# A change to a kernel

A Trainium2 kernel in raw Bass. Each change is traced through the code before it is run; then its result is given, and at the end why.

## The inputs

From the reference program:

~~~python
D_MODEL = 2048
BATCH = 1
SEQ = 256
DEPTH = 1
D_MIX = D_MODEL
D_CONF = D_MIX // 2
D_SC = D_MIX - D_CONF
CONF_KERNEL = 31
SC_KERNEL = 3
D_IN_PROJ = 2 * D_CONF + 3 * D_SC
PEER_HEADS = 8
N_KEYS = 128
N_EXPERTS = N_KEYS * N_KEYS
D_KEY = 256
D_HALF = D_KEY // 2
TOPK_HALF = 16
TOPK = 16
TOKEN_BLOCK = 128
LN_EPS = 1e-5
DEEPNORM_ALPHA = (2.0 * DEPTH) ** 0.25
DEEPNORM_BETA = (8.0 * DEPTH) ** -0.25
kernel_name = 'hybrid_conformer_shortconv_peer_layer'
_drawn_inputs = setup_inputs
def setup_inputs(seed: int = 0) -> dict:
    key = jax.random.key(seed)
    ks = jax.random.split(key, 20)
    f32 = jnp.float32
    L = DEPTH
    def nrm(k, shape, scale):
        return jax.random.normal(k, shape, f32) * scale
    return {
        'x': jax.random.normal(ks[0], (BATCH, SEQ, D_MODEL), f32),
        'w_in': nrm(ks[1], (L, D_MODEL, D_IN_PROJ), D_MODEL ** -0.5),
        'b_in': nrm(ks[2], (L, D_IN_PROJ), 0.02),
        'conf_conv_w': nrm(ks[3], (L, CONF_KERNEL, D_CONF), CONF_KERNEL ** -0.5),
        'conf_conv_b': nrm(ks[4], (L, D_CONF), 0.02),
        'conf_ln_g': 1.0 + nrm(ks[5], (L, D_CONF), 0.02),
        'conf_ln_b': nrm(ks[6], (L, D_CONF), 0.02),
        'sc_conv_w': nrm(ks[7], (L, SC_KERNEL, D_SC), SC_KERNEL ** -0.5),
        'sc_conv_b': nrm(ks[8], (L, D_SC), 0.02),
        'w_out': nrm(ks[9], (L, D_MIX, D_MODEL), D_MIX ** -0.5 * DEEPNORM_BETA),
        'b_out': nrm(ks[10], (L, D_MODEL), 0.02),
        'ln1_g': 1.0 + nrm(ks[11], (L, D_MODEL), 0.02),
        'ln1_b': nrm(ks[12], (L, D_MODEL), 0.02),
        'w_q': nrm(ks[13], (L, D_MODEL, PEER_HEADS * D_KEY), D_MODEL ** -0.5),
        'sub_keys': nrm(ks[14], (L, PEER_HEADS, 2, N_KEYS, D_HALF), D_HALF ** -0.5),
        'peer_u': nrm(ks[15], (L, N_EXPERTS, D_MODEL), D_MODEL ** -0.5),
        'peer_v': nrm(ks[16], (L, N_EXPERTS, D_MODEL), DEEPNORM_BETA),
        'ln2_g': 1.0 + nrm(ks[17], (L, D_MODEL), 0.02),
        'ln2_b': nrm(ks[18], (L, D_MODEL), 0.02),
    }
def setup_inputs(seed=0):
    import zlib
    import numpy as np
    out = dict(_drawn_inputs(seed))
    spreads = {}
    factors = {'conf_ln_g': 2.901, 'conf_ln_b': 3.508, 'sc_conv_b': 2.734, 'ln2_g': 2.826, 'ln2_b': 2.842}
    for name, (base, spread) in spreads.items():
        noise = np.random.default_rng([zlib.crc32(name.encode()), seed]).standard_normal(out[name].shape)
        drawn = base * np.exp(spread * noise) if base else spread * noise
        out[name] = __import__('jax').numpy.asarray(drawn.astype(out[name].dtype))
    for name, factor in factors.items():
        out[name] = (out[name] * factor).astype(out[name].dtype)
    return out
~~~

## The kernel

This version passes the check below. Parts that the changes do not touch are left out, as marked.

~~~python
import concourse.bass as bass
from concourse import mybir
from contextlib import ExitStack
P = 128
T = 256
TB = T // P
D = 2048
KT = D // P
HALF = KT // 2
CONF_TILES = 8
SC_TILES = 8
TAPS = 31
SC_TAPS = 3
HEADS = 8
TOPK = 16
N_KEYS = 128
DCH = 512
NCH = D // DCH
GROUP = 4
GROUPS = N_KEYS // GROUP
BATCH = 8
INNER = 2
OUTER = BATCH // INNER
JOINED = 2
JCOLS = JOINED * DCH
NB = T // BATCH
PICKS = HEADS * TOPK
ROWS = 4
PICKS_IN = 8
PART_OF_TILE = 2
DUMP_ENDS = [16, 32, 48, 64, 80, 96, 112, 120, 124, N_KEYS]
DUMPS = len(DUMP_ENDS)
PARTS = 2
LOWER = 2.0 ** 11
EXPONENT = 0x7F800000
FRACTION = 0x007FFFFF
ONE = 0x3F800000
ALPHA = 2.0 ** 0.25
EPS = 1e-5
RAW = 4
SPLIT = 4
LEAD = 3
HLEAD = LEAD + 1
U_CONF = 0
U_SC = U_CONF + 2 * 2 * CONF_TILES
U_OUT = U_SC + 3 * 2 * SC_TILES
U_Q = U_OUT + NCH * HALF
U_UP = U_Q + 2 * 2 * HEADS
U_DOWN = U_UP + 2 * N_KEYS
U_END = U_DOWN + 2 * NCH * GROUPS
EXP_AT = 5
SEL_AT = 14
U_ROUTED = U_UP + 36
GATE0 = 18
GATE_STEP = 3
COEF0_AT = 122
X1_BACK_AT, LN2_AT, PIECE_STEP = 64, 112, 6
DUMP_TILES = [115, 116, 117, 118, 119, 120, 121, 123, 126]
LAST = 4
ORDER = [0, 2, 1, 3]
G_LAST = GROUPS - LAST
G_EARLY = 18
U_LAST = U_DOWN + 2 * NCH * G_LAST
def gate_tile(m):
    return GATE0 + GATE_STEP * m
def gated_tokens(c):
    return BATCH * len([m for m in range(NB) if gate_tile(m) <= c])
def coef_slot(g):
    return g % 2 if g <= G_LAST else 1 + g - G_LAST
def down_unit(g, j):
    if g < G_LAST:
        return U_DOWN + 2 * NCH * g + 2 * ORDER.index(j)
    return U_LAST + 2 * LAST * ORDER.index(j) + 2 * (g - G_LAST)
DOWN_ORDER = [(g, j, h) for g in range(G_LAST) for j in ORDER for h in range(2)] + \
    [(g, j, h) for j in ORDER for g in range(G_LAST, GROUPS) for h in range(2)]
def blocks_of(j):
    return [0] if j < JOINED else [0, 1]
# ... lines 78 to 81 left out
RAW_LATE = 3
RING = RAW + RAW_LATE
U_DEEP = U_DOWN + RAW
def raw_slot(u):
    return (u - U_DEEP) % RING if isinstance(u, int) and u >= U_DEEP else u % RAW
def raw_loads(u):
    before = U_DEEP // RAW if raw_slot(u) < RAW else 0
    return before + (u - U_DEEP) // RING + 1
def raw_before(u):
    if u < U_DEEP:
        return u - RAW
    if u - RING >= U_DEEP:
        return u - RING
    return u - RAW if raw_slot(u) < RAW else None
V_UNITS = 2 * JOINED * GROUPS
COPY0, COPY1 = 24, U_DOWN - 8
def pick_unit(k):
    return U_DOWN + 18 + (U_LAST - U_DOWN - 2) * k // PICKS
def acts_issued(k):
    return min(PICKS, 2 * PICKS_IN + max(0, k - ROWS + 1))
PC_B = 0
PC_CW = PC_B + 2 * CONF_TILES + 3 * SC_TILES
PC_CB = PC_CW + CONF_TILES * TAPS
PC_LG = PC_CB + CONF_TILES
PC_LB = PC_LG + CONF_TILES
PC_SW = PC_LB + CONF_TILES
PC_SB = PC_SW + SC_TILES * SC_TAPS
PC_END = PC_SB + SC_TILES
def build(nc, x_t, x_nat, w_in, w_out, w_q, u_w, v_w, params, sub_keys, b_out, ln1_g, ln1_b, ln2_g, ln2_b, out):
# ... lines 111 to 115 left out
    ALU = mybir.AluOpType
    ACT = mybir.ActivationFunctionType
    AX = mybir.AxisListType
    ds = bass.ds
    ctx = ExitStack()
    with ctx:
        def sb(name, shape, dt, where=ctx):
            return where.enter_context(nc.sbuf_tensor(name, shape, dt))
        def sem(name):
            return ctx.enter_context(nc.semaphore(name))
        raw = sb("raw", [P, RAW, HALF * P], f32)
        w_hi = [sb(f"w_hi{i}", [P, HALF * P], f32r) for i in range(SPLIT)]
        w_lo = [sb(f"w_lo{i}", [P, HALF * P], f32r) for i in range(SPLIT)]
# ... lines 129 to 132 left out
        def coefs(name, where):
            return [sb(f"{name}_{part}", [P, GROUP, T], f32r, where) for part in ("hi", "lo")]
# ... lines 135 to 137 left out
        row_late = sb("row_late", [P, JCOLS], f32, down0)
        down0.close()
        iota_t = sb("iota_t", [P, N_KEYS, INNER], f16)
        tab1 = sb("tab1", [P, T], f16)
        tab2 = sb("tab2", [P, T], f16)
        gate_p = sb("gate_p", [P, T], bf16)
        gate_t = sb("gate_t", [P, PARTS, T], f16)
        oh1 = sb("oh1", [P, OUTER, N_KEYS, INNER], bf16)
        gtmp = sb("gtmp", [P, N_KEYS, BATCH], f32)
        oh2g = sb("oh2g", [P, OUTER, PARTS, N_KEYS, INNER], f16)
        down1 = ExitStack()
        c_sets += [coefs("c1", down1)]
        raw_late = sb("raw_late", [P, RAW_LATE, HALF * P], f32, down1)
        rows = [sb(f"rows{i}", [P, JCOLS], f32, down1) for i in range(ROWS - 1)] + [row_late]
        down1.close()
        xt_hi = sb("xt_hi", [P, KT, T], f32r)
        xt_lo = sb("xt_lo", [P, KT, T], f32r)
        early = ExitStack()
        mix_hi = sb("mix_hi", [P, KT, T], f32r, early)
        mix_lo = sb("mix_lo", [P, KT, T], f32r, early)
        cacc = sb("cacc", [P, 2, CONF_TILES, T], f32, early)
        xt_raw = sb("xt_raw", [P, KT, T], f32, early)
        ln_g = xt_raw[:, 0:8, :].rearrange("p a b -> p (a b)")
        ln_b = xt_raw[:, 8:16, :].rearrange("p a b -> p (a b)")
        apad = sb("apad", [P, CONF_TILES, TAPS - 1 + T], f32, early)
        bo = sb("bo", [P, D], f32, early)
        prm = sb("prm", [P, PC_END], f32, early)
        scpad = sb("scpad", [P, SC_TAPS - 1 + T], f32, early)
        sct = sb("sct", [P, 2, T], f32, early)
        sig = sb("sig", [P, 2, T], f32, early)
        hval = sb("hval", [P, 2, T], f32, early)
        smix = sb("smix", [P, T], f32, early)
# ... lines 170 to 208 left out
        def raw_of(u):
            slot = raw_slot(u)
            return raw[:, slot, :] if slot < RAW else raw_late[:, slot - RAW, :]
        def parts_of(u):
            if isinstance(u, int) and u >= U_END - SPLIT:
                return tail_hi[u % SPLIT], tail_lo[u % SPLIT]
            return w_hi[u % SPLIT], w_lo[u % SPLIT]
# ... lines 216 to 219 left out
        x1_dram = nc.dram_tensor("x1_spill", [TB, P, D], f32, kind="Internal").ap()
        hid_dram = nc.dram_tensor("hid_spill", [P * N_KEYS * P, 1], f32, kind="Internal").ap()
        hid_tiles = hid_dram.rearrange("(p c t) o -> p c (t o)", c=N_KEYS, p=P, t=P)
        v_rows = nc.dram_tensor("v_rows", [N_KEYS * N_KEYS, JOINED * DCH], f32, kind="Internal").ap()
        v_rows_of = v_rows.rearrange("(p g e) (j c) -> p g e j c", p=P, e=2, c=DCH)
        psum = ctx.enter_context(nc.psum_tensor("psum", [P, 8, DCH], f32))
        bank = [psum[:, i, :] for i in range(8)]
# ... lines 227 to 234 left out
        def gate_part(w, e0, e1):
            return gate_psum[:, w, e0:e1, :]
        def tile_pair(c):
            return hid[:, c, :]
        y_banks = [[bank[6], bank[7]], [bank[4], bank[5]], [bank[1], bank[3]], [bank[0], bank[2]]]
        def x1_bank(b, d):
            return y_banks[d][b]
        def v_bank(j, b):
            return bank[2 + j if j < JOINED else 4 + 2 * (j - JOINED) + b]
        picked = psum[:, 0:JOINED, :].rearrange("p k c -> p (k c)")
        def x2_place(b, d):
            return picked[:, d * DCH:(d + 1) * DCH] if b and d < JOINED else v_bank(d, b)
        USED0, GLU0, S0, TAPS0 = 1, 2, 2, 1
# ... lines 248 to 250 left out
        used = sem("used")
# ... lines 252 to 286 left out
        x1hi_done = sem("x1hi_done")
        x1lo_done = sem("x1lo_done")
        x1_out = sem("x1_out")
        res_in = sem("res_in")
        keys_in = sem("keys_in")
        qt_done = sem("qt_done")
        s_ready = sem("s_ready")
        s_copied = sem("s_copied")
        rt = sem("rt")
        rt_exp_in = sem("rt_exp_in")
        rt_exp = sem("rt_exp")
        sel_done = sem("sel_done")
        sel_tr = sem("sel_tr")
        tabs_copied = sem("tabs_copied")
        tabs_done = sem("tabs_done")
        gelu_done = sem("gelu_done")
        hid_done = sem("hid_done")
        oh1_eq = sem("oh1_eq")
        oh1_done = sem("oh1_done")
        oh2_eq = sem("oh2_eq")
        oh2_done = sem("oh2_done")
        g_done = sem("g_done")
        g_copied = sem("g_copied")
        g_added = sem("g_added")
        g_folded = sem("g_folded")
        chi_done = sem("chi_done")
        clo_done = sem("clo_done")
        chi_late = sem("chi_late")
        clo_late = sem("clo_late")
        ln2_in = sem("ln2_in")
        ln2_rstd = sem("ln2_rstd")
# ... lines 318 to 339 left out
        PER_HEAD = 2 * 10 + 2 + 10
        def wait_lo(engine, u, slot_u):
            slot = slot_u % SPLIT
            engine.wait_ge(lo_done[slot], u - slot + SPLIT)
        def vector_takes(u):
            return u < U_Q or u >= U_ROUTED
        @block.sync
        def _(sp):
            def load(u, src):
                if u >= RAW:
                    before = raw_before(u)
                    if before is None:
                        sp.wait_ge(used, USED0 + U_DOWN)
                    else:
                        wait_lo(sp, before, before)
                sp.dma_start(raw_of(u), src).then_inc(raw_in[raw_slot(u)], 16)
            def load_x(c):
                sp.dma_start(xt_raw[:, 4 * c:4 * c + 4, :], x_t[:, 4 * c:4 * c + 4, :]).then_inc(xt_in[c], 16)
# ... lines 358 to 365 left out
            def copy_unit(n):
                g, j, h = n // (2 * JOINED), n // 2 % JOINED, n % 2
                sp.dma_start(v_rows_of[:, 2 * g + h, :, j, :],
                             v_w[2 * NCH * g + 2 * j + h].rearrange("p (e c) -> p e c", c=DCH))\
                    .then_inc(v_copied[n % 2], 16)
            def copies_by(u):
                return V_UNITS * min(max(u - COPY0, 0), COPY1 - COPY0) // (COPY1 - COPY0)
            def stream(src, base, first, end):
                for n in range(first, end):
                    u = base + n
                    load(u, src[n])
                    for m in range(copies_by(u), copies_by(u + 1)):
                        copy_unit(m)
# ... lines 379 to 386 left out
            for dst, src in ((ln_g, ln1_g), (ln_b, ln1_b)):
                sp.dma_start(dst, src.to_broadcast([P, D])).then_inc(ln1_in, 16)
            for n, half_unit in enumerate((0, 2, 1, 3)):
                load(U_Q + n, w_q[half_unit])
# ... lines 391 to 397 left out
            for n, (g, j, h) in enumerate(DOWN_ORDER):
# ... lines 399 to 405 left out
                if at == 0 and 0 <= i < TB * NCH:
                    sl = slice(i % NCH * DCH, (i % NCH + 1) * DCH)
                    sp.dma_start(res[:, i // NCH, sl], x1_dram[i // NCH, :, sl]).then_inc(res_in, 16)
                i, at = divmod(n - LN2_AT, PIECE_STEP)
                if at == 0 and 0 <= i < 2 * NCH:
                    sl = slice(i % NCH * DCH, (i % NCH + 1) * DCH)
                    dst, src = ((ln2g, ln2_g), (ln2b, ln2_b))[i // NCH]
                    sp.dma_start(dst[:, sl], src[:, sl].to_broadcast([P, DCH])).then_inc(ln2_in, 16)
                load(U_DOWN + n, v_w[2 * NCH * g + 2 * j + h])
            for n, (b, d) in enumerate(LN2_VECTOR):
# ... lines 416 to 420 left out
        def _(pool):
            nc.gpsimd.iota(iota[:, :], [[1, P]], base=0, channel_multiplier=0,
                           allow_small_or_imprecise_dtypes=True).then_inc(iota_done, 1)
            pool.wait_ge(iota_done, 1)
            nc.gpsimd.tensor_copy(iota_t[:, :, :], iota[:, :].unsqueeze(2).to_broadcast([P, P, INNER]))\
# ... lines 426 to 430 left out
            nc.gpsimd.iota(sp_tok[:, :], [[1, 1]], base=0, channel_multiplier=1,
                           allow_small_or_imprecise_dtypes=True).then_inc(tok_done, 1)
            pool.wait_ge(pool_done, 4)
            nc.gpsimd.affine_select(out=ident[:, :], in_=ident[:, :], compare_op=ALU.not_equal, fill=1.0,
                                    base=0, pattern=[[-1, P]], channel_multiplier=1).then_inc(pool_done, 1)
            def stream_rest(first, end):
                assert first % RAW == 0 and end % RAW == 0
                with pool.Fori(first // RAW, end // RAW) as i:
                    for s in range(RAW):
                        if not vector_takes(end - RAW + s):
                            pool.wait_ge(hi_done, RAW * i + s + 1)
                            nc.gpsimd.tensor_tensor(w_lo[s][:, :], raw[:, s, :], w_hi[s][:, :].bitcast(f32),
                                                    ALU.subtract).then_inc(lo_done[s], SPLIT)
            stream_rest(U_Q, U_UP)
            stream_rest(U_UP, U_ROUTED)
            def gather_rows(k):
                if k >= ROWS:
                    pool.wait_ge(picked_done, k - ROWS + 1)
                nc.gpsimd.indirect_dma_start(
                    rows[k % ROWS][:, :], None, v_rows,
                    bass.IndirectOffsetOnAxis(sp_idx[:, 1, k:k + 1], 0)).then_inc(rows_in[k % ROWS], 16)
            def gather_acts(first, end):
                for k in range(first, end):
                    nc.gpsimd.indirect_dma_start(
                        sp_coef[:, k:k + 1], None, hid_dram,
                        bass.IndirectOffsetOnAxis(sp_idx[:, 0, k:k + 1], 0)).then_inc(act_in[k // PICKS_IN], 16)
            pool.wait_ge(idx_done, 1)
            for done in v_copied:
                pool.wait_ge(done, 16 * V_UNITS // 2)
            pool.wait_ge(used, USED0 + U_DOWN)
            pool.wait_ge(g_folded, NB)
            for k in range(ROWS):
# ... lines 463 to 469 left out
            for n, (b, d) in enumerate(LN2_POOL):
                sl = slice(d * DCH, (d + 1) * DCH)
                pool.wait_ge(normed, 2 * n + 2)
                nc.gpsimd.tensor_tensor(res[:, b, sl], res[:, b, sl], ln2g[:, sl], ALU.mult).then_inc(pool_ln, 1)
                pool.wait_ge(pool_ln, n + 1)
                nc.gpsimd.tensor_tensor(res[:, b, sl], res[:, b, sl], ln2b[:, sl], ALU.add).then_inc(fin_pool, 1)
        @block.scalar
        def _(act):
            def hi(u, slot_u):
                if isinstance(u, int) and u >= U_DEEP:
                    act.wait_ge(raw_in[raw_slot(u)], 16 * raw_loads(u))
                else:
                    act.wait_ge(raw_in[slot_u % RAW], 16 // RAW * (u - slot_u % RAW) + 16)
                if isinstance(u, int) and u >= U_END - SPLIT:
                    act.wait_ge(clo_done, 23)
                    act.wait_ge(hid_out, 16 * DUMPS)
                elif not isinstance(u, int) or u >= SPLIT:
                    act.wait_ge(used, USED0 + u - (SPLIT - 1))
                nc.scalar.activation(parts_of(slot_u)[0][:, :], raw_of(slot_u), ACT.Copy).then_inc(hi_done, 1)
            def x_hi(c):
                act.wait_ge(xt_in[c], 16)
                nc.scalar.activation(xt_hi[:, 4 * c:4 * c + 4, :], xt_raw[:, 4 * c:4 * c + 4, :],
                                     ACT.Copy).then_inc(xhi_done, 1)
# ... lines 493 to 502 left out
            with act.Fori(0, CONF_TILES // 2) as i:
                for b in range(2):
                    u = U_CONF + 8 * i + 4 * b
                    t = 2 * i + b
                    for s in range(3):
                        hi(u + HLEAD + s, U_CONF + 4 * b + HLEAD + s)
                    act.wait_ge(used, USED0 + u + 4)
                    act.wait_ge(glu_done, GLU0 + t - 1)
                    nc.scalar.activation(sig[:, b, :], bank[2 + b][:, 0:T], ACT.Sigmoid,
# ... lines 512 to 515 left out
            with act.Fori(0, SC_TILES // 4) as i:
                for b in range(4):
                    u = U_SC + 24 * i + 6 * b
                    t = 4 * i + b
                    for s in range(2, 5):
                        hi(u + HLEAD + s, U_SC + 6 * b + HLEAD + s)
                    act.wait_ge(used, USED0 + u + 6)
                    act.wait_ge(s_done, S0 + t - 1)
                    nc.scalar.activation(hval[:, b % 2, :], bank[2 + b % 2][:, 0:T], ACT.Identity,
# ... lines 525 to 530 left out
            def stream_hi(first, n):
                for u in range(first, first + n):
                    hi(u, u)
# ... lines 534 to 562 left out
            def scores_out(t):
                act.wait_ge(s_ready, t + 1)
                nc.scalar.activation(s_all[:, t, :], bank[6 + t % 2][:, 0:T], ACT.Copy).then_inc(s_copied, 1)
            for t in range(2 * HEADS):
                u = U_Q + 2 * t
                hi(u + HLEAD, u + HLEAD)
                if t:
                    scores_out(t - 1)
                act.wait_ge(used, USED0 + (u + 2 if t else u + 3))
                if t >= 2:
                    act.wait_ge(s_ready, t - 1)
                nc.scalar.activation(q_t[t % 2][:, :], bank[4 + t % 2][:, 0:T], ACT.Copy).then_inc(qt_done, 1)
                hi(u + HLEAD + 1, u + HLEAD + 1)
            def gelu(c):
                n = gated_tokens(c)
                act.wait_ge(used, USED0 + U_UP + 2 * c + 2)
                if c == 0:
                    act.wait_ge(x1_out, 16)
                parts = []
                if n < T:
                    parts.append((hid[:, c, n:T], n, T))
                if n:
                    if c - 2 >= GATE0:
                        act.wait_ge(hid_done, c - 1 - GATE0)
                    parts.append((bank[6 + c % 2][:, 0:n], 0, n))
                for dst, t0, t1 in parts:
                    i = nc.scalar.activation(dst, bank[c % 2][:, t0:t1], ACT.Gelu)
                    i.then_inc(gelu_done, PART_OF_TILE // len(parts))
            def dump(n):
                c0, c1 = DUMP_ENDS[n - 1] if n else 0, DUMP_ENDS[n]
                act.wait_ge(g_folded, NB)
                if c1 > GATE0:
                    act.wait_ge(hid_done, c1 - GATE0)
                act.dma_start(hid_tiles[:, c0:c1, :], hid[:, c0:c1, P:T]).then_inc(hid_out, 16)
            def gates_out(m):
                e = gate_tile(m)
                act.wait_ge(g_done, m + 1)
                nc.scalar.activation(hid[:, e:N_KEYS, BATCH * m:BATCH * (m + 1)], gate_part(0, e, N_KEYS), ACT.Copy)\
                    .then_inc(g_copied, 1)
                if m:
                    act.wait_ge(g_folded, m)
                nc.scalar.activation(gtmp[:, 0:e, :], gate_part(0, 0, e), ACT.Copy).then_inc(g_copied, 1)
            def coef_hi(g):
                act.wait_ge(g_folded, NB)
                if GROUP * (g + 1) > GATE0:
                    act.wait_ge(hid_done, GROUP * (g + 1) - GATE0)
                if g == 1:
                    act.wait_ge(used, USED0 + U_DOWN)
                elif 2 <= g <= G_LAST:
                    act.wait_ge(used, USED0 + down_unit(g - 2, NCH - 1) + 2)
                elif g > G_LAST:
                    act.wait_ge(clo_done, 15)
# ... lines 615 to 619 left out
                nc.scalar.activation(hi_c[:, :, :], hid[:, mine, :], ACT.Copy)\
                    .then_inc(chi_done if g <= G_LAST else chi_late, 1)
            for c in range(N_KEYS):
                u = U_UP + 2 * c
# ... lines 624 to 670 left out
        def _(dve):
            tt = nc.vector.tensor_tensor
            ts = nc.vector.tensor_scalar
            stt = nc.vector.scalar_tensor_tensor
            def lo(u, slot_u):
                if vector_takes(slot_u):
                    dve.wait_ge(hi_done, u + 1)
                    hi_w, lo_w = parts_of(slot_u)
                    tt(lo_w[:, :], raw_of(slot_u), hi_w[:, :].bitcast(f32),
                       ALU.subtract).then_inc(lo_done[slot_u % SPLIT], SPLIT)
            def stream_lo(first, n):
                for u in range(first, first + n):
                    lo(u, u)
# ... lines 684 to 686 left out
            def x_lo(c):
                dve.wait_ge(xhi_done, c + 1)
                tt(xt_lo[:, 4 * c:4 * c + 4, :], xt_raw[:, 4 * c:4 * c + 4, :],
                   xt_hi[:, 4 * c:4 * c + 4, :].bitcast(f32), ALU.subtract).then_inc(xlo_done, 1)
            lo(0, 0)
            x_lo(0)
# ... lines 693 to 699 left out
            def tap(t, k, first_wait):
                a = apad[:, ds(t, 1), k:k + T]
                w = prm[:, ds(PC_CW + TAPS * t + k, 1)]
                s = cacc[:, k % 2, ds(t, 1), :]
                dve.wait_ge(taps_done, TAPS0 + first_wait)
                if k == 0:
                    i = ts(s, a, w, prm[:, ds(PC_CB + t, 1)], ALU.mult, ALU.add)
                elif k == 1:
                    i = ts(s, a, w, None, ALU.mult)
                else:
                    i = stt(s, a, w, s, ALU.mult, ALU.add)
                i.then_inc(taps_done, 1)
            chain = [0]
            def link(ins):
                chain[0] += 1
                ins.then_inc(ln_chain, 1)
                return chain[0]
            def x1_in(b, d):
                return y_banks[d][b]
            def x2_in(b, d):
                return x2_place(b, d)
            def columns(x, b, d):
                return x[:, b, d * DCH:(d + 1) * DCH]
            def add_chunk(b, d):
                return link(tt(x1_in(b, d), x1_in(b, d), columns(acc, b, d), ALU.add))
            def chunk_stats(b, d, added, x_in):
                dve.wait_ge(ln_chain, added)
                return link(nc.vector.bn_stats(stats[:, b, d, :], x_in(b, d)))
            def moments(b):
                dve.wait_ge(ln_chain, chain[0])
                dve.wait_ge(ln_chain, link(nc.vector.bn_aggr(mv[:, b, :],
                                                             stats[:, b, :, :].rearrange("p c s -> p (c s)"))))
                nc.vector.tensor_scalar_add(mv[:, b, 1:2], mv[:, b, 1:2], EPS).then_inc(ln_var, 1)
            def inverse(b, count):
                dve.wait_ge(ln_std, count)
                return link(nc.vector.reciprocal(rstd[:, b, :], rstd[:, b, :]))
            def centre(b, d, g, x_in):
                return link(stt(x_in(b, d), x_in(b, d), mv[:, b, 0:1], g[:, d * DCH:(d + 1) * DCH],
                                ALU.subtract, ALU.mult))
            def scale(b, d, b_, needs, done, x_in, x_out):
                dve.wait_ge(ln_chain, needs)
                stt(columns(x_out, b, d), x_in(b, d), rstd[:, b, :], b_[:, d * DCH:(d + 1) * DCH],
                    ALU.mult, ALU.add).then_inc(done, 1)
            def x1_lo(n):
                b, d = X1_ORDER[n]
                dve.wait_ge(x1hi_done, n + 1)
                tt(xt_lo[:, 4 * d:4 * d + 4, b * P:(b + 1) * P], x1_bank(b, d)[:, :].rearrange("p (k t) -> p k t", t=P),
                   xt_hi[:, 4 * d:4 * d + 4, b * P:(b + 1) * P].bitcast(f32), ALU.subtract).then_inc(x1lo_done, 1)
            H1 = 14
            stream_lo(U_CONF + LEAD, 4)
            with dve.Fori(0, CONF_TILES // 2) as i:
                for b in range(2):
# ... lines 752 to 754 left out
                    stt(apad[:, ds(t, 1), TAPS - 1:TAPS - 1 + T].rearrange("p a t -> p (a t)"), bank[b][:, 0:T],
                        prm[:, ds(PC_B + 2 * t, 1)], sig[:, b, :], ALU.add, ALU.mult).then_inc(glu_done, 1)
                    dve.wait_ge(glu_done, GLU0 + t + 1)
                    for s in range(4):
# ... lines 759 to 763 left out
            for b in range(TB):
                stt(acc[:, b, :], acc[:, b, :], ALPHA, bo[:, :], ALU.mult, ALU.add).then_inc(xres_done, 1)
                stream_lo(U_SC + LEAD + 4 + b, 1)
            T1 = H1 * CONF_TILES
            H2 = TAPS - H1
            LO_AT = (1, 4, 7, 10, 13, H2 - 1)
            MIX_AT = 9
# ... lines 771 to 804 left out
            dve.wait_ge(taps_done, TAPS0 + T1 + H2 * CONF_TILES)
            tt(cacc[:, 0, :, :], cacc[:, 0, :, :], cacc[:, 1, :, :], ALU.add).then_inc(cconv_done, 1)
            dve.wait_ge(cconv_done, 1)
            def sum_tiles(src, done):
                n = CONF_TILES // 2
                tt(cacc[:, 1, 0:n, :], cacc[:, src, 0:n, :], cacc[:, src, n:2 * n, :], ALU.add).then_inc(done, 1)
                for k in range(1, 3):
                    n //= 2
                    dve.wait_ge(done, k)
                    tt(cacc[:, 1, 0:n, :], cacc[:, 1, 0:n, :], cacc[:, 1, n:2 * n, :], ALU.add).then_inc(done, 1)
# ... lines 815 to 840 left out
            for d in range(NCH - 1):
                stream_lo(lo_next, o + 21 + 4 * d - lo_next)
                lo_next = o + 21 + 4 * d
                dve.wait_ge(used, USED0 + U_OUT + 4 * (NCH + d + 1))
                added = [add_chunk(b, d) for b in range(TB)]
                for b in range(TB):
                    chunk_stats(b, d, added[b], x1_in)
            stream_lo(lo_next, U_Q + LEAD - lo_next)
            def centre1(b, d):
                return centre(b, d, ln_g, x1_in)
            def scale1(b, d, needs):
                scale(b, d, ln_b, needs, x1_done, x1_in, acc)
# ... lines 853 to 863 left out
            scale1(0, 2, c02)
            dve.wait_ge(used, USED0 + U_Q)
            chunk_stats(1, d, add_chunk(1, d), x1_in)
            moments(1)
# ... lines 868 to 882 left out
            NEG = -3.0e38
            def top16(src, rest, v, idx, first):
                steps = [
                    lambda b: nc.vector.max(v(b, 0), src(b)),
# ... lines 887 to 898 left out
            for t in range(2 * HEADS):
# ... lines 900 to 907 left out
                if two:
                    r1 = PER_HEAD * h + 20
                    dve.wait_ge(rt, r1)
                    for b in range(TB):
                        tt(cand[:, b, :, :],
                           hv[0][:, b, :].unsqueeze(2).to_broadcast([P, TOPK, TOPK]),
                           hv[1][:, b, :].unsqueeze(1).to_broadcast([P, TOPK, TOPK]), ALU.add).then_inc(rt, 1)
                    dve.wait_ge(rt, r1 + 2)
                    dve.nop(nofuse=True)
# ... lines 917 to 920 left out
            R = [PER_HEAD * HEADS]
            def link_rt(ins):
                R[0] += 1
                ins.then_inc(rt, 1)
# ... lines 925 to 937 left out
            def matches(n):
                half, b, h = decodes[n]
                link_rt(tt(eq[n % 2], tab_f[:, half, b, h:h + H4].unsqueeze(2).to_broadcast([P, H4, TOPK, TOPK]),
                        iota16.unsqueeze(1).to_broadcast([P, H4, TOPK, TOPK]), ALU.is_equal))
# ... lines 942 to 961 left out
            def then(i):
                n_sp[0] += 1
                i.then_inc(sp_chain, 1)
            def after():
                dve.wait_ge(sp_chain, n_sp[0])
# ... lines 967 to 1005 left out
            dve.wait_ge(tabs_copied, 2)
            def keys_of(tab, t0):
                return tab[:, t0:t0 + BATCH].rearrange("p (o i) -> p o i", i=INNER).unsqueeze(2)\
                    .to_broadcast([P, OUTER, N_KEYS, INNER])
            all_keys = iota_t[:, :, :].unsqueeze(1).to_broadcast([P, OUTER, N_KEYS, INNER])
            def onehot1(m):
                t0 = BATCH * m
                if m:
                    dve.wait_ge(g_done, m)
                tt(oh1[:, :, :, :], all_keys, keys_of(tab1, t0), ALU.is_equal).then_inc(oh1_eq, 1)
                dve.wait_ge(oh1_eq, m + 1)
                tt(oh1[:, :, :, :], oh1[:, :, :, :], keys_of(gate_p, t0), ALU.mult).then_inc(oh1_done, 1)
            def onehot2(m):
                t0 = BATCH * m
                if m:
                    dve.wait_ge(g_done, m)
                tt(oh2g[:, :, 0, :, :], all_keys, keys_of(tab2, t0), ALU.is_equal).then_inc(oh2_eq, 1)
            def gated(m):
                t0 = BATCH * m
                dve.wait_ge(oh2_eq, m + 1)
                for w in (1, 0):
                    if w == 0:
                        dve.wait_ge(oh2_done, PARTS * m + 1)
                    tt(oh2g[:, :, w, :, :], oh2g[:, :, 0, :, :], keys_of(gate_t[:, w], t0),
                       ALU.mult).then_inc(oh2_done, 1)
            def gates_in(m):
                e = gate_tile(m)
                sl = slice(BATCH * m, BATCH * (m + 1))
                dve.wait_ge(g_copied, 2 * m + 2)
                stt(hid[:, e:N_KEYS, sl], gate_part(1, e, N_KEYS), 1.0 / LOWER, hid[:, e:N_KEYS, sl],
                    ALU.mult, ALU.add).then_inc(g_added, 1)
                stt(gtmp[:, 0:e, :], gate_part(1, 0, e), 1.0 / LOWER, gtmp[:, 0:e, :],
                    ALU.mult, ALU.add).then_inc(g_added, 1)
                dve.wait_ge(g_added, 2 * m + 2)
                dve.wait_ge(gelu_done, PART_OF_TILE * e)
                tt(hid[:, 0:e, sl], hid[:, 0:e, sl], gtmp[:, 0:e, :], ALU.mult).then_inc(g_folded, 1)
            def gate_tile_of(c):
                n = gated_tokens(c)
                dve.wait_ge(gelu_done, PART_OF_TILE * (c + 1))
                tt(hid[:, c, 0:n], bank[6 + c % 2][:, 0:n], hid[:, c, 0:n], ALU.mult).then_inc(hid_done, 1)
            def coef_lo(g):
                hi_c, lo_c = c_sets[coef_slot(g)]
                mine = slice(GROUP * g, GROUP * (g + 1))
                if g <= G_LAST:
                    dve.wait_ge(chi_done, g + 1)
                else:
                    dve.wait_ge(chi_late, g - G_LAST)
                tt(lo_c[:, :, :], hid[:, mine, :], hi_c[:, :, :].bitcast(f32), ALU.subtract)\
                    .then_inc(clo_done if g <= G_LAST else clo_late, 1)
            def pick_coefs(n):
                sl = slice(PICKS_IN * n, PICKS_IN * (n + 1))
                dve.wait_ge(act_in[n], 16 * PICKS_IN)
                tt(sp_coef[:, sl], sp_coef[:, sl], sp_once[:, sl], ALU.mult).then_inc(coef_done, 1)
            def pick(k):
                if k % PICKS_IN == 0:
                    pick_coefs(k // PICKS_IN)
                dve.wait_ge(coef_done, k // PICKS_IN + 1)
                dve.wait_ge(rows_in[k % ROWS], 16 * (k // ROWS + 1))
                if k == 0:
                    dve.wait_ge(gelu_done, PART_OF_TILE * N_KEYS)
                    i = ts(picked[:, :], rows[0][:, :], sp_coef[:, 0:1], None, ALU.mult)
                else:
                    dve.wait_ge(picked_done, k)
                    i = stt(picked[:, :], rows[k % ROWS][:, :], sp_coef[:, k:k + 1], picked[:, :], ALU.mult, ALU.add)
                i.then_inc(picked_done, 1)
            onehot1(0)
            onehot2(0)
            gated(0)
            for c in range((U_ROUTED - LEAD - U_UP) // 2, N_KEYS):
                u = U_UP + 2 * c + LEAD
                at = (c - GATE0) % GATE_STEP
                m = (c - GATE0) // GATE_STEP + 1
                if u >= U_ROUTED:
                    lo(u, u)
                if c > GATE0:
                    gate_tile_of(c - 1)
                if c > GATE0 and m < NB and at == 1:
                    onehot1(m)
                if c > GATE0 and m < NB and at == 2:
                    onehot2(m)
                if u + 1 >= U_ROUTED:
                    lo(u + 1, u + 1)
                if c > GATE0 and m < NB and at == 2:
                    gated(m)
                if c >= GATE0 and at == 0 and m - 1 < NB:
                    gates_in(m - 1)
                if c == COEF0_AT:
                    coef_lo(0)
            def add_down(b, d):
                return link(stt(x2_in(b, d), columns(res, b, d), ALPHA, x2_in(b, d), ALU.mult, ALU.add))
            for u in range(U_DOWN, U_END):
                if u + LEAD < U_END:
                    lo(u + LEAD, u + LEAD)
                if u == U_DOWN:
                    gate_tile_of(N_KEYS - 1)
                if u in coef_at:
                    coef_lo(coef_at[u])
                for k in range(PICKS):
                    if pick_unit(k) == u:
                        pick(k)
                p, n = (u - U_LAST) // (2 * LAST), (u - U_LAST) % (2 * LAST)
                if u >= U_LAST and p and n in (2, 4):
                    j, b = ORDER[p - 1], n // 2 - 1
                    if b in blocks_of(j):
                        dve.wait_ge(used, USED0 + U_LAST + 2 * LAST * p)
                        dve.wait_ge(res_in, 16 * TB * NCH)
                        chunk_stats(b, j, add_down(b, j), x2_in)
# ... lines 1113 to 1115 left out
            def centre2(b, d):
                return centre(b, d, ln2g[:, :], x2_in)
            def scale2(b, d, needs):
                scale(b, d, ln2b[:, :], needs, fin, x2_in, res)
            def rstd_out():
                dve.wait_ge(ln_chain, chain[0])
                nc.vector.memset(stats[:, 1, 0, 0:1], 0.0).then_inc(ln2_rstd, 1)
# ... lines 1123 to 1132 left out
            scale2(1, 1, c11)
            dve.wait_ge(used, USED0 + U_END)
            chunk_stats(0, d, add_down(0, d), x2_in)
            moments(0)
# ... lines 1137 to 1144 left out
        @block.tensor
        def _(pe):
            mm = nc.tensor.matmul
            def stationary_unit(u, slot_u, half, dst, x_ready=None):
                wait_lo(pe, u, slot_u)
                hi_w, lo_w = w_hi[slot_u % SPLIT], w_lo[slot_u % SPLIT]
                for k in range(HALF):
                    kk = HALF * half + k
                    if x_ready and k % 4 == 0:
                        pe.wait_ge(x_ready, kk // 4 + 1)
                    sl = slice(k * P, (k + 1) * P)
                    st, en = half == 0 and k == 0, half == 1 and k == HALF - 1
                    mm(dst, hi_w[:, sl], xt_hi[:, kk, :], start=st, stop=False)
                    mm(dst, hi_w[:, sl], xt_lo[:, kk, :], start=False, stop=False)
                    i = mm(dst, lo_w[:, sl], xt_hi[:, kk, :], start=False, stop=en)
                i.then_inc(used, 1)
            pe.wait_ge(pool_done, 5)
            for _ in range(28):
                nc.tensor.transpose(bank[7][:, 0:P], ident[:, :], ident[:, :])
            with pe.Fori(0, CONF_TILES // 2) as i:
                for b in range(2):
                    t = 2 * i + b
                    pe.wait_ge(glu_done, GLU0 + t - 1)
                    for w in range(2):
                        for h in range(2):
                            n = 4 * b + 2 * w + h
                            stationary_unit(U_CONF + 8 * i + n, U_CONF + n, h, bank[2 * w + b][:, 0:T], xlo_done)
            with pe.Fori(0, SC_TILES // 4) as i:
                for b in range(4):
                    t = 4 * i + b
                    if b < 2:
# ... lines 1176 to 1181 left out
            def out_units(u0, k0, d, first, last):
                whole = not (last and d == NCH - 1)
                for n, blocks in [(n, [0, 1]) for n in range(4)] if whole else [(n, [b]) for b in (0, 1) for n in range(4)]:
                    wait_lo(pe, u0 + n, u0 + n)
                    hi_w, lo_w = w_hi[(u0 + n) % SPLIT], w_lo[(u0 + n) % SPLIT]
                    for k in range(2):
                        kk = k0 + 2 * n + k
                        if u0 < U_OUT + 4:
                            pe.wait_ge(s_done, S0 + kk - CONF_TILES + 1)
                        if u0 == U_OUT + 4 * NCH and k == 0:
                            pe.wait_ge(a_lo_done, n // 2 + 1)
# ... lines 1193 to 1200 left out
                    if 1 in blocks:
                        i.then_inc(used, 1)
                    elif n == 3:
                        i.then_inc(y0_done, 1)
            for d in range(2):
                out_units(U_OUT + 4 * d, CONF_TILES, d, True, False)
            pe.wait_ge(csum_done, 3)
            mm(bank[0][:, 0:T], ones[:, :], cacc[:, 1, 0, :], start=True, stop=True).then_inc(mean_done, 1)
            out_units(U_OUT + 8, CONF_TILES, 2, True, False)
            pe.wait_ge(sqsum_done, 3)
            mm(bank[2][:, 0:T], ones[:, :], cacc[:, 1, 0, :], start=True, stop=True).then_inc(var_done, 1)
            pe.wait_ge(veps_done, 1)
            out_units(U_OUT + 12, CONF_TILES, 3, True, False)
# ... lines 1214 to 1216 left out
            def transpose_x1(n):
                b, d = X1_ORDER[n]
                pe.wait_ge(x1_done, n + 1)
                for k in range(4):
                    i = nc.tensor.transpose(x1_bank(b, d)[:, k * P:(k + 1) * P],
                                            acc[:, b, d * DCH + k * P:d * DCH + (k + 1) * P], ident[:, :])
                i.then_inc(x1_tr, 1)
            for n in range(X1_HALF):
                transpose_x1(n)
            pe.wait_ge(keys_in, 16)
            def scores(t):
                pe.wait_ge(qt_done, t + 1)
                if t >= 2:
                    pe.wait_ge(s_copied, t - 1)
                for b in range(TB):
                    i = mm(bank[6 + t % 2][:, b * P:(b + 1) * P], q_t[t % 2][:, b * P:(b + 1) * P],
                           keys[:, N_KEYS * t:N_KEYS * (t + 1)], start=True, stop=True)
                i.then_inc(s_ready, 1)
            def up_half(c, h, c_ring):
                u = U_UP + 2 * c + h
                if h == 0 and not (isinstance(c, int) and c < 2):
                    pe.wait_ge(gelu_done, PART_OF_TILE * (c - 1))
                stationary_unit(u, U_UP + 2 * c_ring + h, h, bank[c_ring % 2][:, 0:T])
            pe.wait_ge(x1lo_done, X1_HALF)
            stationary_unit(U_Q, U_Q, 0, bank[4][:, 0:T])
            for n in range(X1_HALF, TB * NCH):
                transpose_x1(n)
            stationary_unit(U_Q + 1, U_Q + 1, 0, bank[5][:, 0:T])
            pe.wait_ge(x1lo_done, 8)
            for t in range(2):
                stationary_unit(U_Q + 2 + t, U_Q + 2 + t, 1, bank[4 + t][:, 0:T])
            scores(0)
            for t in range(2, 2 * HEADS):
                u = U_Q + 2 * t
                pe.wait_ge(qt_done, t - 1)
                stationary_unit(u, u, 0, bank[4 + t % 2][:, 0:T])
                scores(t - 1)
                stationary_unit(u + 1, u + 1, 1, bank[4 + t % 2][:, 0:T])
            pe.wait_ge(qt_done, 2 * HEADS - 1)
            up_half(0, 0, 0)
            scores(2 * HEADS - 1)
            up_half(0, 1, 0)
            pe.wait_ge(qt_done, 2 * HEADS)
            def up(c, c_ring, between=None):
                up_half(c, 0, c_ring)
                if between:
                    between()
                up_half(c, 1, c_ring)
            def transpose_selections():
                pe.wait_ge(sel_done, 1)
                pe.wait_ge(once_done, 1)
                for w in range(3):
                    for b in range(TB):
                        i = nc.tensor.transpose(bank[4 + w][:, b * P:(b + 1) * P],
                                                sel[:, w, b].rearrange("p h k -> p (h k)"), ident[:, :])
                i.then_inc(sel_tr, 1)
            def gate_batch(m):
                pe.wait_ge(oh1_done, m + 1)
                pe.wait_ge(oh2_done, PARTS * m + PARTS)
                if not (isinstance(m, int) and m == 0):
                    pe.wait_ge(g_added, 2 * m)
                for t in range(BATCH):
                    i = mm(bank[2 + t // 2][:, (t % 2) * PARTS * N_KEYS:(t % 2 + 1) * PARTS * N_KEYS], oh1[:, t // INNER, :, t % INNER],
                           oh2g[:, t // INNER, :, :, t % INNER].rearrange("p w e -> p (w e)"), start=True, stop=True)
                i.then_inc(g_done, 1)
            up(1, 1)
            with pe.Fori(1, SEL_AT // 2) as i:
                for r in range(2):
                    up(2 * i + r, r)
            for c in range(SEL_AT // 2 * 2, GATE0):
                up(c, c, transpose_selections if c == SEL_AT else None)
            def gate_round(i, first):
                for r in range(2 * GATE_STEP):
                    m = 2 * i + r // GATE_STEP
                    up(GATE0 + 2 * GATE_STEP * i + r, r, (lambda: gate_batch(m)) if r % GATE_STEP == 0 else None)
            gate_round(0, True)
            with pe.Fori(1, NB // 2) as i:
                gate_round(i, False)
            with pe.Fori((GATE0 + GATE_STEP * NB) // 2, N_KEYS // 2) as i:
                for r in range(2):
                    up(2 * i + r, r)
            def down(u, ur, j, h, pair, blocks, first=False, last=False):
                wait_lo(pe, u, ur)
                hi_w, lo_w = parts_of(ur)
                hi_c, lo_c = pair
                for e in range(2):
                    w1, w2 = hi_w[:, e * DCH:(e + 1) * DCH], lo_w[:, e * DCH:(e + 1) * DCH]
                    st, en = first and h == 0 and e == 0, last and h == 1 and e == 1
                    n = 2 * h + e
                    for b in blocks:
                        c1, c2 = hi_c[:, n, b * P:(b + 1) * P], lo_c[:, n, b * P:(b + 1) * P]
                        mm(v_bank(j, b), c1, w1, start=st, stop=False)
                        mm(v_bank(j, b), c1, w2, start=False, stop=False)
                        i = mm(v_bank(j, b), c2, w1, start=False, stop=en)
                return i
            def group(g, slot, first=False):
                pe.wait_ge(clo_done, g + 1)
                for i, j in enumerate(ORDER):
                    if first and j == 0:
                        pe.wait_ge(g_added, 2 * NB)
                    if first and j == 3:
                        pe.wait_ge(hid_done, N_KEYS - GATE0)
                    for h in range(2):
                        n = 2 * i + h
                        down(U_DOWN + 2 * NCH * g + n, U_DOWN + n, j, h, c_sets[slot], blocks_of(j), first)\
                            .then_inc(used, 1)
            group(0, 0, True)
            with pe.Fori(0, (G_LAST - 2) // 2) as p:
# ... lines 1325 to 1327 left out
            for j in ORDER[:-1]:
                for g in range(G_LAST, GROUPS):
# ... lines 1330 to 1333 left out
                    for h in range(2):
                        u = down_unit(g, j) + h
                        down(u, u, j, h, c_sets[coef_slot(g)], blocks_of(j), False, g == GROUPS - 1).then_inc(used, 1)
            for b in (1, 0):
                for g in range(G_LAST, GROUPS):
                    for h in range(2):
                        u = down_unit(g, NCH - 1) + h
                        i = down(u, u, NCH - 1, h, c_sets[coef_slot(g)], [b], False, g == GROUPS - 1)
                        if not b:
                            i.then_inc(used, 1)
                if b:
                    i.then_inc(v1_done, 1)
_OUT_SHAPE = (1, T, D)
def kernel(**inputs):
# ... lines 1348 to 1354 left out
    def stationary_units(w):
        n = w.shape[1] // P
        return w.reshape(2, HALF, P, n, P).transpose(3, 0, 2, 1, 4)
# ... lines 1358 to 1383 left out
    for name, value in laid.items():
        value = _np.ascontiguousarray(value)
        arrays[f"in_{name}_dram"] = value
        args.append(nc.dram_tensor(f"in_{name}_dram", value.shape, _mybir.dt.from_np(value.dtype),
                                   kind="ExternalInput").ap())
    args.append(nc.dram_tensor("out_dram", _OUT_SHAPE[1:], _mybir.dt.float32, kind="ExternalOutput").ap())
# ... lines 1390 to 1393 left out
~~~

## The check

Each version is built for the chip and then run in the instruction-level simulator with its race detector on. The run must end, and the outputs must be finite and agree with the reference within bounds. A version can fail by a data race, a semaphore race, a deadlock, NaN or inf, wrong values, a read of memory that it has not written, or a refusal by the build. The simulator fills memory that was never written with NaN and refuses most reads of bytes that still belong to an earlier tile. The race detector takes semaphore waits and drains, with what follows from them, as order. Queue order serves between TensorE's matmuls and transposes, except in the row-tile case below; on another engine it does not order a compute instruction's write after an earlier compute instruction's read, whatever the distance. It also counts as data races, when nothing orders them, two engines on one PSUM bank and 32-partition quadrant, reads included; two matmuls from different row tiles of one tiling mode into one bank and quadrant; and two Pool instructions in which different Q7 cores both read or both write the same 16 partitions, the cores being counted from each operand's start partition. A wait on an engine's compute instruction covers its earlier compute instructions. Most reads of SBUF or PSUM bytes last written under another tensor's name are refused, padding included.

## Change 1, to the kernel above

~~~diff
--- before.py
+++ after.py
@@ -52,6 +52,7 @@
 SEL_AT = 14
 U_ROUTED = U_UP + 36
 GATE0 = 18
+WIDE0 = GATE0
 GATE_STEP = 3
 COEF0_AT = 122
 X1_BACK_AT, LN2_AT, PIECE_STEP = 64, 112, 6
@@ -150,8 +151,8 @@
         raw_late = sb("raw_late", [P, RAW_LATE, HALF * P], f32, down1)
         rows = [sb(f"rows{i}", [P, JCOLS], f32, down1) for i in range(ROWS - 1)] + [row_late]
         down1.close()
-        xt_hi = sb("xt_hi", [P, KT, T], f32r)
-        xt_lo = sb("xt_lo", [P, KT, T], f32r)
+        xt = sb("xt", [P, KT, 2, T], f32r)
+        xt_hi, xt_lo = xt[:, :, 0, :], xt[:, :, 1, :]
         early = ExitStack()
         mix_hi = sb("mix_hi", [P, KT, T], f32r, early)
         mix_lo = sb("mix_lo", [P, KT, T], f32r, early)
@@ -299,6 +300,7 @@
         sel_tr = sem("sel_tr")
         tabs_copied = sem("tabs_copied")
         tabs_done = sem("tabs_done")
+        halves_added = sem("halves_added")
         gelu_done = sem("gelu_done")
         hid_done = sem("hid_done")
         oh1_eq = sem("oh1_eq")
@@ -578,6 +580,8 @@
                 act.wait_ge(used, USED0 + U_UP + 2 * c + 2)
                 if c == 0:
                     act.wait_ge(x1_out, 16)
+                if c >= WIDE0:
+                    act.wait_ge(halves_added, c - WIDE0 + 1)
                 parts = []
                 if n < T:
                     parts.append((hid[:, c, n:T], n, T))
@@ -586,7 +590,8 @@
                         act.wait_ge(hid_done, c - 1 - GATE0)
                     parts.append((bank[6 + c % 2][:, 0:n], 0, n))
                 for dst, t0, t1 in parts:
-                    i = nc.scalar.activation(dst, bank[c % 2][:, t0:t1], ACT.Gelu)
+                    src = bank[6 + c % 2][:, T:2 * T] if c >= WIDE0 else bank[c % 2][:, 0:T]
+                    i = nc.scalar.activation(dst, src[:, t0:t1], ACT.Gelu)
                     i.then_inc(gelu_done, PART_OF_TILE // len(parts))
             def dump(n):
                 c0, c1 = DUMP_ENDS[n - 1] if n else 0, DUMP_ENDS[n]
@@ -1039,6 +1044,11 @@
                 dve.wait_ge(g_added, 2 * m + 2)
                 dve.wait_ge(gelu_done, PART_OF_TILE * e)
                 tt(hid[:, 0:e, sl], hid[:, 0:e, sl], gtmp[:, 0:e, :], ALU.mult).then_inc(g_folded, 1)
+            def add_halves(c):
+                dve.wait_ge(used, USED0 + U_UP + 2 * c + 2)
+                both = bank[c % 2]
+                nc.vector.tensor_reduce(bank[6 + c % 2][:, T:2 * T], both.rearrange("p (a t) -> p t a", a=2), AX.X,
+                                        ALU.add).then_inc(halves_added, 1)
             def gate_tile_of(c):
                 n = gated_tokens(c)
                 dve.wait_ge(gelu_done, PART_OF_TILE * (c + 1))
@@ -1075,6 +1085,8 @@
                 u = U_UP + 2 * c + LEAD
                 at = (c - GATE0) % GATE_STEP
                 m = (c - GATE0) // GATE_STEP + 1
+                if c > WIDE0:
+                    add_halves(c - 1)
                 if u >= U_ROUTED:
                     lo(u, u)
                 if c > GATE0:
@@ -1089,10 +1101,11 @@
                     gated(m)
                 if c >= GATE0 and at == 0 and m - 1 < NB:
                     gates_in(m - 1)
-                if c == COEF0_AT:
+                if c == COEF0_AT + 1:
                     coef_lo(0)
             def add_down(b, d):
                 return link(stt(x2_in(b, d), columns(res, b, d), ALPHA, x2_in(b, d), ALU.mult, ALU.add))
+            add_halves(N_KEYS - 1)
             for u in range(U_DOWN, U_END):
                 if u + LEAD < U_END:
                     lo(u + LEAD, u + LEAD)
@@ -1157,6 +1170,20 @@
                     mm(dst, hi_w[:, sl], xt_hi[:, kk, :], start=st, stop=False)
                     mm(dst, hi_w[:, sl], xt_lo[:, kk, :], start=False, stop=False)
                     i = mm(dst, lo_w[:, sl], xt_hi[:, kk, :], start=False, stop=en)
+                i.then_inc(used, 1)
+            def wide_unit(u, slot_u, half, both):
+                wait_lo(pe, u, slot_u)
+                hi_w, lo_w = w_hi[slot_u % SPLIT], w_lo[slot_u % SPLIT]
+                for k in range(HALF):
+                    kk = HALF * half + k
+                    sl = slice(k * P, (k + 1) * P)
+                    st, en = half == 0 and k == 0, half == 1 and k == HALF - 1
+                    x_both = xt[:, kk, :, :].rearrange("p a t -> p (a t)")
+                    if not en:
+                        mm(both, hi_w[:, sl], x_both, start=st, stop=False)
+                    i = mm(both[:, 0:T], lo_w[:, sl], xt_hi[:, kk, :], start=False, stop=False)
+                    if en:
+                        i = mm(both, hi_w[:, sl], x_both, start=False, stop=True)
                 i.then_inc(used, 1)
             pe.wait_ge(pool_done, 5)
             for _ in range(28):
@@ -1232,11 +1259,14 @@
                     i = mm(bank[6 + t % 2][:, b * P:(b + 1) * P], q_t[t % 2][:, b * P:(b + 1) * P],
                            keys[:, N_KEYS * t:N_KEYS * (t + 1)], start=True, stop=True)
                 i.then_inc(s_ready, 1)
-            def up_half(c, h, c_ring):
+            def up_half(c, h, c_ring, wide=False):
                 u = U_UP + 2 * c + h
                 if h == 0 and not (isinstance(c, int) and c < 2):
                     pe.wait_ge(gelu_done, PART_OF_TILE * (c - 1))
-                stationary_unit(u, U_UP + 2 * c_ring + h, h, bank[c_ring % 2][:, 0:T])
+                if wide:
+                    wide_unit(u, U_UP + 2 * c_ring + h, h, bank[c_ring % 2])
+                else:
+                    stationary_unit(u, U_UP + 2 * c_ring + h, h, bank[c_ring % 2][:, 0:T])
             pe.wait_ge(x1lo_done, X1_HALF)
             stationary_unit(U_Q, U_Q, 0, bank[4][:, 0:T])
             for n in range(X1_HALF, TB * NCH):
@@ -1257,11 +1287,11 @@
             scores(2 * HEADS - 1)
             up_half(0, 1, 0)
             pe.wait_ge(qt_done, 2 * HEADS)
-            def up(c, c_ring, between=None):
-                up_half(c, 0, c_ring)
+            def up(c, c_ring, between=None, wide=False):
+                up_half(c, 0, c_ring, wide)
                 if between:
                     between()
-                up_half(c, 1, c_ring)
+                up_half(c, 1, c_ring, wide)
             def transpose_selections():
                 pe.wait_ge(sel_done, 1)
                 pe.wait_ge(once_done, 1)
@@ -1288,13 +1318,13 @@
             def gate_round(i, first):
                 for r in range(2 * GATE_STEP):
                     m = 2 * i + r // GATE_STEP
-                    up(GATE0 + 2 * GATE_STEP * i + r, r, (lambda: gate_batch(m)) if r % GATE_STEP == 0 else None)
+                    up(GATE0 + 2 * GATE_STEP * i + r, r, (lambda: gate_batch(m)) if r % GATE_STEP == 0 else None, True)
             gate_round(0, True)
             with pe.Fori(1, NB // 2) as i:
                 gate_round(i, False)
             with pe.Fori((GATE0 + GATE_STEP * NB) // 2, N_KEYS // 2) as i:
                 for r in range(2):
-                    up(2 * i + r, r)
+                    up(2 * i + r, r, None, True)
             def down(u, ur, j, h, pair, blocks, first=False, last=False):
                 wait_lo(pe, u, ur)
                 hi_w, lo_w = parts_of(ur)
~~~

### Trace

1. Hunks in order.
 - `WIDE0 = GATE0`, so 18.
 - `xt_hi` and `xt_lo` become views of one tensor `xt` of shape [P, 16, 2, 256].
 - New semaphore `halves_added`.
 - `gelu(c)` for c >= 18 waits on `halves_added` and reads `bank[6 + c % 2]` columns 256 to 511.
 - New DVE `add_halves(c)` reads all of bank c%2 and writes columns 256 to 511 of bank 6+c%2. It is called at DVE iteration c+1, and for tile 127 after the loop.
 - `coef_lo(0)` moves from iteration 122 to 123.
 - New `wide_unit`; `up_half`, `up` and the gate and tail loops pass `wide`.

2. The SBUF tensor. Two tensors of 16*256*4 = 16 KiB per partition become one of 32 KiB, so there is no growth. The writers `x_hi`, `x_lo` and `x1_lo` index the views with three dimensions, a block step of 512 elements and unit inner step. Does `x_both` read unwritten bytes? `xt[:, kk, :, :]` flattened is 512 contiguous elements: 256 of hi, then 256 of lo. Both sets are written before the up phase, because `pe.wait_ge(x1lo_done, 8)` precedes it and each `x1_lo` waits on `x1hi_done`. All eight (b, d) blocks cover 16 k-tiles by 256 tokens. Same tensor name, so this closes.

3. The matmul. `mm(both, ..., x_both)` has 512 output columns of fp32, exactly one 2 KiB bank, which the Trainium skill's PSUM page gives as the limit for one matmul. For half 0, k = 0, `start=True` clears the bank's bits and sets all 512 columns. The following `lo_w * xt_hi` accumulates on columns 0 to 255. For half 1, k = 7, the lo product goes first and the wide one ends with `stop=True`. Columns 0 to 255 hold hi·hi + lo·hi, and columns 256 to 511 hold hi·lo. Their sum is the same three products as `stationary_unit`. Between the halves `gate_batch` writes banks 2 to 5 only, so the open group in bank 0 or 1 keeps its bits.

4. Loop indices. `gate_round(0)` runs c = 18 to 23 with rings 0 to 5; the last gate trip, i = 15, runs c = 108 to 113; the tail loop starts at (18 + 96)/2 = 57, so c = 114, and ends at 127. Every base is even, so `bank[c_ring % 2]` equals bank c%2. Every c from 18 is wide, and 0 to 17 are narrow, matching `c >= WIDE0` in `gelu`.

5. Counts on `halves_added`. The DVE loop starts at (36-3)//2 = 16. The test `c > WIDE0` first holds at 19, giving `add_halves(18)`, value 1; `gelu(18)` waits 1. Iteration 61 adds tile 60, value 43, and `gelu(60)` waits 43. Iteration 127 adds tile 126, value 109. The call after the loop adds tile 127, value 110, and `gelu(127)` waits 110. Only DVE increments it.

6. The reduce operand. The view `"p (a t) -> p t a"` with a = 2 pairs column t with column 256 + t; the X reduction leaves [P, 256] fp32. There is one PSUM input, and the output is fp32 in PSUM, which VectorE may read and write. `AX.X` and `ALU.add` are passed by position; the printed lines do not show that signature.

7. Bank c%2: can PE overwrite while DVE reads? `up_half(c)` waits `gelu_done >= 2*(c-1)`, which includes `gelu(c-2)`, which waited for `add_halves(c-2)`. For c = 20 the value is 38, gelus 0 to 18. The order carries through, and neighbouring tiles use the other bank. At c = 18 the wait is 34, so `gelu(16)`'s read of bank 0 is over.

8. Bank 6+c%2. `add_halves(20)` at iteration 21 writes bank 6 where ACT read for `gelu(18)`. DVE passed `gate_tile_of(18)` at iteration 19, which waits `gelu_done >= 38`, so both activations of `gelu(18)` finished. That same route orders `add_halves(18)` before `add_halves(20)` on the same bytes without relying on the DVE queue. `gate_tile_of` reads only columns 0 to n-1, at most 256, so there is no overlap with the reduce output.
 In reverse, could `gelu(20)`'s first part read bank 6 while DVE reads it for `gate_tile_of(18)`? Its wait on `halves_added >= 3` covers that earlier DVE instruction. At n = 256, from c = 111, only the bank part remains, reading 256 to 511 and writing 0 to 255.

9. First use of banks 6 and 7. Score copies and the selection transposes used them earlier. `add_halves(18)` waits for `used` of tile 18, and PE passed `gelu_done >= 34`, so score copies, earlier on ACT, are covered. Selections are consumed before the one-hots, after `dve.wait_ge(tabs_copied, 2)`. The copy lines are left out, but `gate_batch(0)` inside tile 18 depends on their products.

10. Deadlock by iteration order. DVE iteration c starts with `add_halves(c-1)`, needing all units of tile c-1, up to offset 2c-1. `lo` has already reached offset 2(c-1)+4 = 2c+2. So PE can finish. Then `gate_tile_of(c-1)` needs `gelu(c-1)`, which needs the reduce just issued.
 `gates_in(j)` at c = 18+3j needs gelus through 17+3j; `add_halves(17+3j)` opened that iteration (for j = 0 tile 17 is narrow). It also needs `gates_out(j)`. If ACT placed `gelu(18+3j)` before `gates_out(j)`, that gelu would wait for iteration 19+3j, behind `gates_in(j)`: a cycle. The ACT loop body is left out, so this stays open; `gates_out(j)` waits for a mid-tile batch, `gelu` for the tile's end, so the gate copy is ready first.

11. `coef_lo(0)`. Should ACT issue `coef_hi(0)` behind `gelu(122)`, that gelu needs `add_halves(122)` at iteration 123; the old place, iteration 122, would then wait on itself. At 123 `coef_lo(0)` follows that reduce. PE consumes `clo_done` first in `group(0)`, after tile 127, so the delay is harmless.

12. The end of the phase. `add_halves(127)` reads bank 1 and writes bank 7. The loop's last `lo` was U_DOWN+2, so nothing PE needs for tile 127 is behind it. `pick(0)` then overwrites banks 0 and 1 from DVE itself; queue order would not suffice, but `dve.wait_ge(gelu_done, PART_OF_TILE * N_KEYS)` reaches `gelu(127)`, which waited `halves_added >= 110`. PE's j = 3 units on banks 6 and 7 wait `hid_done >= 110`, which follows `gate_tile_of(127)`. The dumps wait on older tiles: the one at 126 needs `gate_tile_of(123)`, at iteration 124.

13. Weighing. No fault follows from the printed lines. The riskiest new access is the reduce writing banks 6 and 7 beside ACT, closed by `dve.wait_ge(gelu_done, PART_OF_TILE * (c + 1))`. The residue is a hang from the unseen ACT order and the positional reduce arguments. The forecast is a pass.

Verdict before the run: it passes the check (chance of passing: 80 in 100).

### Result

The version passed the check. It also gave the right result on a Trainium2 chip.

## Why change 1 passed

A near version deadlocked:

~~~text
DeadlockException: Deadlock detected!
simulate(): machine quiescent with 7 timeline(s) still parked — deadlock:
  Core 0: ACT waits for DVE, DVE waits for ACT.
  The program has branches, so an instruction said to be still to come may never run.
  Core 0: ACT is stuck at I-4622 (EventSemaphore, just before kernel.py:594): halves_added (Sem166) is 104 and must be >= 105. DVE I-10064 (TensorReduce, kernel.py:1050) would add 1, but comes 1 instruction after I-10062, where DVE is stuck; 5 more instructions would add to it.
[cut]
~~~

From that version to this one:

~~~diff
--- before.py
+++ after.py
@@ -1102,5 +1102,5 @@
                 if c >= GATE0 and at == 0 and m - 1 < NB:
                     gates_in(m - 1)
-                if c == COEF0_AT:
+                if c == COEF0_AT + 1:
                     coef_lo(0)
             def add_down(b, d):
~~~

The place most likely to break is the order of two in-order queues. `gelu(c)` on ACT now waits `halves_added >= c - WIDE0 + 1`, while DVE issues `add_halves(c)` only at iteration c + 1. Any DVE wait at iteration c for ACT work queued behind `gelu(c)` therefore closes a cycle. `if c == COEF0_AT + 1:` keeps `coef_lo(0)` behind `add_halves(122)`.

The near version had `if c == COEF0_AT:`. Its message gives ACT waiting for 105: 122 - 18 + 1, so `gelu(122)`. The value 104 is tiles 18 to 121. The missing `TensorReduce` is tile 122, and the five more are tiles 123 to 127. DVE was stuck one instruction earlier, likely in `coef_lo(0)` at `dve.wait_ge(chi_done, g + 1)`; the message does not name that wait, and the ACT loop placing `coef_hi(0)` is left out.

The rule comes from the code and the message: a queue's wait must not depend on its own later instruction.

The PSUM reuse also holds. `gate_tile_of(c - 2)` waits for `gelu(c - 2)` before `add_halves(c)` rewrites its bank, and PE's `gelu_done` wait covers the reduce that read bank c % 2.

The trace in hindsight. The forecast was right. Step 11 decided it: it derived, on the condition that `coef_hi(0)` follows `gelu(122)`, the cycle that the near run's 104 against 105 confirms. Step 10 left open whether ACT puts `gelu(18+3j)` before `gates_out(j)`; the completed run settles that no such cycle exists. The run and the build also settle step 6's doubt about the positional `AX.X` and `ALU.add`. Steps 10, 11 and the dump remark in step 12 rested on the left-out ACT loop, and step 9 partly on left-out copy lines.

To carry over. When a change makes one engine's step wait for a new step that another in-order queue issues an iteration later, recheck every wait that second queue makes before it. A wait for work queued behind the delayed step must move past the new producer, or that work must be queued ahead of the delayed step.
